# A change to a kernel

A Trainium2 kernel in raw Bass. Each change is traced through the code before it is run; then its result is given, and at the end why.

## The inputs

From the reference program:

~~~python
D_MODEL = 1024
BATCH = 1
SEQ = 256
DEPTH = 2
HEAD_DIM = 64
MOBA_HEADS = 8
MOBA_BLOCK = 256
MOBA_TOPK = 3
SB_HEADS = 8
MLA_HEADS = 8
MLA_Q_LORA = 256
MLA_KV_LORA = 128
MLA_NOPE = 64
MLA_ROPE = 32
MLA_V = 64
MLA_QK = MLA_NOPE + MLA_ROPE
ROPE_THETA = 500000.0
PARTIAL_ROT = HEAD_DIM // 4
Q_BLOCK = 128
D_FF = 2816
N_BRANCH = 3
BRANCH_W = 512
N_SUB = 3
EPS = 1e-6
MOBA_W = MOBA_HEADS * HEAD_DIM
SB_W = SB_HEADS * HEAD_DIM
SPLIT_1 = 3 * MOBA_W
SPLIT_2 = SPLIT_1 + 3 * SB_W
SPLIT_3 = SPLIT_2 + MLA_Q_LORA
SPLIT_4 = SPLIT_3 + MLA_KV_LORA
SPLIT_5 = SPLIT_4 + MLA_ROPE
N_IN = SPLIT_5 + N_BRANCH * D_MODEL
CHUNK = 64
N_MIXERS = 2
N_LAYERS_A = (DEPTH + 1) // 2
N_LAYERS_B = DEPTH // 2
A_HEADS = 8
A_HEAD_DIM = 64
A_V_DIM = 2 * A_HEAD_DIM
T5_BUCKETS = 32
T5_MAX_DIST = 1024
B_HEADS = 16
B_HEAD_DIM = D_MODEL // B_HEADS
LEFT_CHUNKS = 8
BAND = (LEFT_CHUNKS + 1) * CHUNK
MAX_REL = 256
N_EXPERTS = 16
N_GROUPS = 4
E_PER_GROUP = N_EXPERTS // N_GROUPS
TOPK_GROUPS = 1
def setup_inputs(seed=0):
    out = dict(first_inputs(seed))
    for name, value in second_inputs(seed + 1).items():
        if name != "x":
            out[name + "_2"] = value
    return out
def setup_inputs(seed=0):
    import zlib
    import numpy as np
    out = dict(_drawn_inputs(seed))
    spreads = {}
    factors = {'mla_q_norm': 3.23,
     'ada_b_2': 4.241,
     'norm_mix_g_2': 8.0,
     'norm_ffn_g_2': 3.979,
     't5_bias_2': 3.646,
     'a_q_gain_2': 8.0,
     'a_k_gain_2': 8.0,
     'a_lambda_2': 3.836,
     'a_subln_g_2': 8.0,
     'b_q_gain_2': 8.0,
     'b_k_gain_2': 8.0,
     'b_rel_bias_2': 8.0}
    for name, (base, spread) in spreads.items():
        noise = np.random.default_rng([zlib.crc32(name.encode()), seed]).standard_normal(out[name].shape)
        drawn = base * np.exp(spread * noise) if base else spread * noise
        out[name] = __import__('jax').numpy.asarray(drawn.astype(out[name].dtype))
    for name, factor in factors.items():
        out[name] = (out[name] * factor).astype(out[name].dtype)
    return out
~~~

## The kernel

This version passes the check below. Parts that the changes do not touch are left out, as marked.

~~~python
from contextlib import ExitStack
import math
import numpy as np
import concourse.bass as bass
from concourse import mybir
F32 = mybir.dt.float32
F32R = mybir.dt.float32r
ACT = mybir.ActivationFunctionType
ALU = mybir.AluOpType
AX = mybir.AxisListType.X
P = 128
S = 256
NT = S // P
D = 1024
KT = D // P
DEPTH = 2
FF = 2816
HD = 64
NH = 8
# ... lines 20 to 24 left out
EXP, EF = 16, 512
GROUPS = 4
# ... lines 27 to 30 left out
CW = 2048
# ... lines 32 to 34 left out
PER_PAIR = 12
RING = 16
EARLY = (12, 14)
PARTS = 3
HEAD_CHUNKS = 16
NVEC = DEPTH * 9 + DEPTH * 6
SLICES = 3
UC = 2 * SLICES
# ... lines 43 to 49 stand in the diff
PROJ_W = 6 * 512 + QL + KVL + ROPE
MQ, MK = 1536, 2304
BRANCHES = (2, 0, 1)
SLOT_HEADS = 3 * NH
MIX_FILL = ([("J", j, half) for j in range(2, 6) for half in range(2)]
            + [("G", 2, 0, 0), ("G", 2, 0, 1), ("G", 2, 1, 0), ("G", 2, 1, 1), ("G", 0, 0, 0), ("G", 0, 0, 1),
               ("B", 2, 0), ("B", 2, 1), ("G", 0, 1, 0), ("G", 0, 1, 1), ("B", 0, 0), ("B", 0, 1),
               ("G", 1, 0, 0), ("G", 1, 0, 1), ("G", 1, 1, 0), ("G", 1, 1, 1), ("B", 1, 0), ("B", 1, 1)])
# ... lines 58 to 98 left out
        for s, name, half in ((q_turns, "qT", 1), (k_turns, "kT", 1), (y_turns, "yT", 0)):
# ... lines 100 to 138 left out
for _name, _w in (("ada_b", NVEC * KT), ("pre", NSUB * KT), ("post", DEPTH * 3 * KT),
# ... lines 140 to 227 left out
def build(nc, wstream, ada_stream, c_in, xin, const_in, vec_in, bgate_in, lam_in, rbias_in, t5_in, rel_in, rw_in, out):
# ... lines 229 to 243 left out
    with ExitStack() as ctx:
        def sb(name, shape, dt=F32):
            return ctx.enter_context(nc.sbuf_tensor(name, shape, dt))
        def sem(name):
            return ctx.enter_context(nc.semaphore(name))
        stage = sb("stage", [P, STAGES, CW])
        w_at = nc.sbuf_base
        w_hi = sb("w_hi", [P, PARTS, CW], F32R)
        w_lo = sb("w_lo", [P, PARTS, CW], F32R)
# ... lines 253 to 256 left out
        hT_hi = sb("hT_hi", [P, KT, S], F32R)
        hT_lo = sb("hT_lo", [P, KT, S], F32R)
# ... lines 259 to 299 left out
        mod = sb("mod", [P, NVEC, KT])
# ... lines 301 to 311 left out
        rw = sb("rw", [P, KT * EXP])
        rw_hi = sb("rw_hi", [P, KT * EXP], F32R)
        rw_lo = sb("rw_lo", [P, KT * EXP], F32R)
# ... lines 315 to 323 left out
        gu = ctx.enter_context(nc.psum_tensor("gu", [P, 2, 512], F32))
        tr = ctx.enter_context(nc.psum_tensor("tr", [P, 2, 512], F32))
        h_banks = [acc[:, j, :] for j in range(4)] + [gu[:, j, :] for j in range(2)]
# ... lines 327 to 330 left out
        hi_ready = sem("hi_ready")
        pe_used = sem("pe_used")
# ... lines 333 to 375 left out
        first_landed = [sem(f"first_landed{m}") for m in range(NORM_SLICES)]
        ident_ld = sem("ident_ld")
        x_ld = sem("x_ld")
        ada_landed = [sem(f"ada_landed{q}") for q in range(SLICES)]
# ... lines 380 to 399 left out
        gate_out = sem("gate_out")
        gate_in = sem("gate_in")
        gate_rows = nc.dram_tensor("gate_rows", (NSUB, D), F32, kind="Internal").ap()
# ... lines 403 to 407 left out
        def moe_tile(n, n0):
# ... lines 409 to 414 left out
            return w_raw[:, e % 2, (n0 + e // 2) % PARTS, :]
# ... lines 416 to 433 left out
        def _(sp):
            def chunk(n, i=0, rounds=1):
                if not isinstance(i, int) or n >= STAGES:
                    past = any(0 <= n - n0 - 3 * MOE_BLOCKS < STAGES for n0 in moe_first)
                    sp.wait_ge(chunk_ready, n + 1 - (RING if past else STAGES) + STAGES * rounds * i)
                at = bass.ds(n + STAGES * rounds * i, 1)
                sp.dma_start(stage[:, n % STAGES, :], wstream[at].rearrange("a p c -> (a p) c")).then_inc(
                    landed[n % STAGES], 16)
            def ada_slice(unit, q, i=0):
                m = SLICES * unit + q
                if not isinstance(i, int) or m >= SLICES:
                    sp.wait_ge(slice_sum, m + 1 - SLICES + 2 * SLICES * i)
                at = bass.ds(m + 2 * SLICES * i, 1)
                sp.dma_start(ada_stage[:, q, :], ada_stream[at].rearrange("a p c -> (a p) c")).then_inc(
                    ada_landed[q], 16)
            def expert_chunk(n, n0):
                if n - n0 >= RING:
                    sp.wait_ge(chunk_ready, n + 1 - RING)
                elif n - n0 in EARLY:
                    sp.wait_ge(chunk_ready, n0 - HEAD_CHUNKS + STAGES)
                elif n - n0 >= STAGES:
                    sp.wait_ge(pe_used, n0 + PARTS)
                else:
                    sp.wait_ge(chunk_ready, n + 1 - STAGES)
# ... lines 458 to 464 stand in the diff
            def stream(n, end):
                while n < end and any(0 <= n - n0 - 3 * MOE_BLOCKS < STAGES for n0 in moe_first):
                    chunk(n)
                    n += 1
                turns = (end - n) // STAGES
                if turns > 1:
                    with sp.Fori(0, turns) as i:
                        for s in range(STAGES):
                            chunk(n + s, i)
                    n += turns * STAGES
# ... lines 475 to 492 stand in the diff
                if k:
                    sp.wait_ge(x_ready, NT * k)
                    for q in range(SLICES):
                        ada_slice(unit_base[k], q)
                stream(n0 + 8, n0 + 9)
                for q in range(SLICES):
                    if early == 2:
                        ada_slice(unit_base[k] + 1, q)
                    chunk(n0 + 9 + q)
                with sp.Fori(0, 4) as i:
                    for a in range(2):
                        for q in range(SLICES):
                            chunk(n0 + 12 + 3 * a + q, i)
# ... lines 506 to 508 left out
                sp.wait_ge(tr_full, ffn_turns[k])
                gate_spread(k)
                if k in merged_turns:
# ... lines 512 to 515 left out
                    sp.wait_ge(tr_full, turns)
                    gate_spread(k + 1)
            for l, n0 in enumerate(moe_first):
# ... lines 519 to 526 left out
                sp.wait_ge(rs_req, head_means[k])
# ... lines 528 to 533 left out
                sp.wait_ge(tr_full, route_turns[k + 1])
# ... lines 535 to 539 left out
            sp.wait_ge(x_ready, NT * NSUB)
            sp.dma_start(out.rearrange("(t p) d -> p t d", p=P), x[:]).then_inc(st_out, 16)
            sp.wait_ge(st_out, 16)
# ... lines 543 to 581 left out
        def _(act):
            ups = 0
            def hi(n, i=0, rounds=1):
                act.wait_ge(landed[slots[n][0]], 16 * (slots[n][1] + 1) + 16 * rounds * i)
                act.wait_ge(pe_used, n + 1 + STAGES * rounds * i)
                act.activation(w_hi[:, n % PARTS, :], stage[:, n % STAGES, :], ACT.Copy).then_inc(hi_ready, 1)
            def hi_half(n, h):
                if h == 0:
                    act.wait_ge(landed[slots[n][0]], 16 * (slots[n][1] + 1))
                    act.wait_ge(pe_used, n + 1)
                c = slice(h * D, (h + 1) * D)
                ins = act.activation(w_hi[:, n % PARTS, c], stage[:, n % STAGES, c], ACT.Copy)
                ins.then_inc(hi_ready if h else hi_part, 1)
# ... lines 595 to 615 left out
            def mean_square(request, at, halves, parts=None, read=None, full=None):
                if request > 1:
                    act.wait_ge(rs_req, request - 1)
                for h in range(2):
# ... lines 620 to 623 left out
                    ins = act.activation(both[:, h, :], halves[h], ACT.Square, scale=D ** -0.5,
                                         accum_out=ss[:, at + 8 * h:at + 8 * h + 1])
                    if h == 0 and read is not None:
# ... lines 627 to 630 left out
            def gated_square(b, k, t):
                if t:
                    act.wait_ge(pe_used, b["n"] + PARTS)
# ... lines 634 to 646 left out
            def ffn(b, nb, k):
# ... lines 648 to 659 left out
                def silu(g, i=0):
                    act.wait_ge(pe_used, n_b(g) + 1 + PARTS + STAGES * i)
                    if not isinstance(i, int) or g >= 1:
                        act.wait_ge(hid_ready, g0 + g + 2 * i)
                    act.activation(pair[:, 0], gu[:, :, 0:BLK], ACT.Silu).then_inc(sg_ready, 1)
                def n_b(g):
                    return n0 + 1 if g == 0 else n0 + 3 * g
                def turn_hi(g, u, i=0):
                    act.wait_ge(tr_full, u + 1 + 2 * i)
                    if not isinstance(i, int) or g >= 1:
                        act.wait_ge(pe_used, n0 + 3 * g + 1 + 1 + PARTS + STAGES * i)
# ... lines 671 to 686 left out
                act.wait_ge(pe_used, n0 + 1 + PARTS)
                act.activation(end_hi, tr[:, hidden_turn(b["u"], nb - 1) % 2, :], ACT.Copy).then_inc(th_ready, 1)
                ahead(n0 + 3 * nb)
            def moe(b, l):
                n0, u0 = b["n"], b["u"]
                end = n0 + 3 * MOE_BLOCKS
                def silu(p, j):
                    act.wait_ge(chunk_ready, moe_up_at(n0, p, j, 1, 1) + 1)
                    act.activation(both[:, j, 0:BLK], gu[:, j, 0:BLK], ACT.Silu).then_inc(sg_ready, 2)
# ... lines 696 to 702 left out
                def next_high(h):
# ... lines 704 to 707 left out
                    act.activation(w_hi[:, end % PARTS, c], stage[:, end % STAGES, c],
                                   ACT.Copy).then_inc(hi_ready if h else next_hi, 1)
                act.nop().then_inc(hi_ready, 3 * MOE_BLOCKS)
# ... lines 711 to 719 left out
            def moe_dense(b):
                n0, g0, end = b["n"], b["hid"], b["n"] + 3 * MOE_BLOCKS
                l = moe_first.index(n0)
                def silu(g, i=0):
# ... lines 724 to 726 left out
                    act.activation(pair[:, 0], gu[:, :, 0:BLK], ACT.Silu).then_inc(sg_ready, 1)
# ... lines 728 to 733 left out
                act.nop().then_inc(hi_ready, 3 * MOE_BLOCKS)
                act.wait_ge(chunk_ready, end)
                ahead(end)
                if end < n_chunks:
                    act.wait_ge(hi_ready, end + 1)
                    act.nop().then_inc(next_hi, 1)
            def heads(b, hd):
# ... lines 741 to 744 left out
                def used(c):
                    act.wait_ge(pe_used, n0 + c + 1 + PARTS)
# ... lines 747 to 773 left out
                def y_high(half, r):
# ... lines 775 to 783 left out
                    act.activation(hT_hi[:, at:at + 2, :].rearrange("p a s -> p (a s)"), src, ACT.Copy).then_inc(th_ready, 1)
# ... lines 785 to 830 left out
            def two_maps(b):
                n0, m0, f0 = b["n"], b["hu"], b["fo"]
                def used(c):
                    act.wait_ge(pe_used, n0 + c + 1 + PARTS)
# ... lines 835 to 863 left out
                def copy(s_):
                    u = b["u"] + MAP_TR["turn", s_]
                    act.wait_ge(tr_full, u + 1)
                    act.wait_ge(tr_free, u + 2)
                    if s_ >= 2:
                        act.wait_ge(o_full, b["ov"] + s_ - 1)
                    act.activation(probT[:, s_ % 2, :], tr[:, u % 2, 0:384], ACT.Copy).then_inc(tr_free, 1)
# ... lines 871 to 946 left out
            def mixer(b, l):
# ... lines 948 to 951 left out
                def used(c):
                    act.wait_ge(pe_used, n0 + c + 1 + PARTS)
# ... lines 954 to 1073 left out
            for at, (step, b) in enumerate(plan):
                kind = step[0]
                if kind == "norm":
                    k = step[1]
                    chunks = k < 3 * DEPTH or (k - 3 * DEPTH) % 2 == 0
                    def high(r):
                        t, half = (r // 2, r % 2) if k else (r % 2, r // 2)
                        act.wait_ge(tf_ready, b["tf"] + r + 1)
                        act.activation(hT_hi[:, 4 * half:4 * half + 4, t * P:(t + 1) * P],
# ... lines 1083 to 1126 left out
                elif kind == "backT":
                    take_hi(b, 4, hT_hi, True)
# ... lines 1129 to 1132 left out
                elif kind == "route":
                    act.wait_ge(logits_made, step[1] + 1)
                    act.activation(logit_exp, gu[0:EXP, 1, 0:S], ACT.Exp, scale=-1.0).then_inc(th_ready, 1)
# ... lines 1136 to 1141 left out
        def _(dve):
# ... lines 1143 to 1149 left out
            def lo(n, i=0, rounds=1):
                dve.wait_ge(hi_ready, n + 1 + STAGES * rounds * i)
                dve.tensor_tensor(w_lo[:, n % PARTS, :], stage[:, n % STAGES, :], w_hi[:, n % PARTS, :].bitcast(F32),
                                  ALU.subtract).then_inc(chunk_ready, 1)
# ... lines 1154 to 1156 left out
            def next_low(n, h):
                dve.wait_ge(hi_ready, n + 1) if h else dve.wait_ge(next_hi, 1)
                c = slice(h * D, (h + 1) * D)
                dve.tensor_tensor(w_lo[:, n % PARTS, c], stage[:, n % STAGES, c],
                                  w_hi[:, n % PARTS, c].bitcast(F32), ALU.subtract).then_inc(next_lo, 1)
            def lo_half(n, h, parts):
                dve.wait_ge(hi_ready, n + 1) if h else dve.wait_ge(hi_part, parts)
                c = slice(h * D, (h + 1) * D)
                ins = dve.tensor_tensor(w_lo[:, n % PARTS, c], stage[:, n % STAGES, c],
                                        w_hi[:, n % PARTS, c].bitcast(F32), ALU.subtract)
# ... lines 1167 to 1170 left out
            def take_lo(b, rounds, dst_hi, dst_lo, cols=None, width=(512, 512, 512, 512)):
                def rest(r):
                    dve.wait_ge(th_ready, b["th"] + r + 1)
                    w = width[r]
                    src = tf[:, (b["tf"] + r) % 2, 0:w] if cols else tr[:, (b["u"] + r) % 2, 0:w]
                    dve.tensor_tensor(flat(dst_lo[:, 2 * r:2 * r + w // S, :]), src,
                                      flat(dst_hi[:, 2 * r:2 * r + w // S, :]).bitcast(F32),
                                      ALU.subtract).then_inc(tr_free, 1)
                for r in range(rounds):
                    if cols:
# ... lines 1181 to 1188 left out
                        if r:
                            rest(r - 1)
                    else:
                        rest(r)
                if cols:
                    rest(rounds - 1)
            dve.nop().then_inc(tr_free, 2)
            mod_flat = flat(mod[:])
            first_uses = [len(range(q, NORM_SLICES, SLICES)) for q in range(SLICES)]
            mods = mod[:].rearrange("p (k v) c -> p k v c", v=3)
            def ada_column(unit, k, i=0):
# ... lines 1200 to 1202 left out
                w, at = ada_stage[:, q, j * D:(j + 1) * D], UC * unit + k
# ... lines 1204 to 1207 left out
            def first_column(m, j):
                if j == 0:
                    dve.wait_ge(first_landed[m], 16)
                w = first_stage[m][:, j * D:(j + 1) * D]
# ... lines 1212 to 1215 left out
            def ada_bias(at, width, i=0):
                dve.wait_ge(slice_sum, (at + width) // 2 + 2 * SLICES * i)
                base = VEC["ada_b"][0] + at
# ... lines 1219 to 1223 left out
            def side_constants():
                dve.wait_ge(rwhi_ready, 1)
                dve.tensor_tensor(rw_lo[:], rw[:], rw_hi[:].bitcast(F32), ALU.subtract).then_inc(rw_ready, 1)
                lam4 = lam[:].rearrange("p (a b e) -> p a b e", a=2, b=2)
                dots = rope_t[:, 0, :].rearrange("p (a e) -> p a e", a=2)
                own(dve.tensor_tensor(dots, lam4[:, :, 0, :], lam4[:, :, 1, :], ALU.mult))
                dve.tensor_reduce(lam_s[:, 0:2], dots, AX, ALU.add).then_inc(lam_dot, 1)
                dve.wait_ge(lam_exp, 1)
                own(dve.tensor_tensor(lam_s[:, 0:1], lam_s[:, 3:4], lam_s[:, 2:3], ALU.subtract))
# ... lines 1233 to 1240 stand in the diff
            ada_bias(0, 2 * NORM_SLICES)
            def late_gate():
                dve.wait_ge(ld, 16 * N_LD)
                ada_bias(2 * NORM_SLICES, KT)
                dve.wait_ge(ada_done, 2)
                gate = mods[:, 0, 2, :]
                own(dve.scalar_tensor_tensor(gate, gate, 1.0, vec[:, VEC["post"][0]:VEC["post"][0] + KT], ALU.add, ALU.mult))
                own(dve.tensor_scalar(gate, gate, 0.5, None, ALU.mult))
                dve.nop().then_inc(gate_made, 1)
            def factors(k):
                scale, gate = mods[:, k, 1, :], mods[:, k, 2, :]
                def gain(name):
                    return vec[:, VEC[name][0] + k * KT:VEC[name][0] + (k + 1) * KT]
                dve.wait_ge(ada_done, 2 + 4 * k if k else 1)
                ins = dve.scalar_tensor_tensor(scale, scale, 1.0, gain("pre"), ALU.add, ALU.mult)
                if 0 < k < 6:
                    own(dve.scalar_tensor_tensor(gate, gate, 1.0, gain("post"), ALU.add, ALU.mult))
# ... lines 1258 to 1263 left out
            def ffn(b, k, nb):
# ... lines 1265 to 1267 left out
                def silu(g, i=0):
                    dve.wait_ge(sg_ready, g0 + g + 1 + 2 * i)
                    dve.tensor_tensor(hid, sg, gu[:, :, BLK:2 * BLK], ALU.mult).then_inc(hid_ready, 1)
# ... lines 1271 to 1274 left out
                def block_(g, i=0):
                    def add(*columns):
                        for c in columns:
                            if g >= first_block[k]:
                                ada_column(unit_base[k] + g - first_block[k], c, i)
                            elif k == 0 and g == 1:
                                at = 2 * NORM_SLICES + c
                                ada_column(at // UC, at % UC)
                    if g == 2 and k == 0:
                        lo(n0 + 3 * g - 1)
                        for c in (6, 7):
                            ada_column((2 * NORM_SLICES + c) // UC, (2 * NORM_SLICES + c) % UC)
# ... lines 1287 to 1322 left out
            def moe(b, k, l):
                n0, th0 = b["n"], b["th"]
                u0 = b["u"]
                def take(what, dst):
                    u = u0 + MOE_TR[what]
                    dve.wait_ge(tr_full, u + 1)
                    dve.tensor_copy(dst, tr[:, u % 2, 0:dst.shape[-1]]).then_inc(tr_free, 1)
# ... lines 1330 to 1340 left out
                def hidden(p, j):
                    dve.wait_ge(sg_ready, b["hid"] + 2 * (2 * p + j + 1))
                    dve.tensor_tensor(both[:, j, BLK:2 * BLK], both[:, j, 0:BLK], gu[:, j, BLK:2 * BLK],
# ... lines 1344 to 1365 left out
            def moe_dense(b, k):
                n0, g0, u0 = b["n"], b["hid"], b["u"]
                def expert_pair(p, i=0):
                    for g in range(4):
# ... lines 1370 to 1372 left out
                        for t in range(NT):
                            ins = dve.scalar_tensor_tensor(pair[:, 1, t, :], pair[:, 0, t, :], gates[:, t, at],
                                                           gu[:, t, BLK:2 * BLK], ALU.mult, ALU.mult)
# ... lines 1376 to 1383 left out
            def soft_max_in(b, a, mask, scale):
                s = a % 2
                dve.wait_ge(s_full, b["sc"] + a + 1)
                dve.scalar_tensor_tensor(prob[:, s, :], gu[:, s, 0:384], scale, mask,
# ... lines 1388 to 1391 left out
            def rotate(x1, x2, cos, sin, w, o1=None, o2=None):
                shape = x1.shape[1:]
# ... lines 1394 to 1648 left out
            def mixer(b, l):
                n0, m0, f0 = b["n"], b["hu"], b["fo"]
                c0 = 6 * 512
                def copy_turn(what, dst):
                    u = b["u"] + MIX_TR[what]
                    dve.wait_ge(tr_full, u + 1)
                    dve.tensor_copy(dst, tr[0:dst.shape[0], u % 2, :]).then_inc(tr_free, 1)
# ... lines 1656 to 1750 left out
                def take_block(s_, t):
                    kind_, n, half = MIX_BLOCKS[FILL_BLOCK[s_]]
                    blk, c = FILL_BLOCK[s_], MIX_PRE + s_
                    dve.wait_ge(pe_used, n0 + c + 1 + PARTS) if t else dve.wait_ge(half_used, m0 + c - 3)
# ... lines 1755 to 1820 left out
            def residual(k, b, t, after=None):
# ... lines 1822 to 1825 left out
                for h in range(2):
# ... lines 1827 to 1833 left out
                    else:
                        dve.wait_ge(pe_used, b["n"] + PARTS)
# ... lines 1836 to 1851 left out
            for at, (step, b) in enumerate(plan):
                kind = step[0]
                if kind == "norm":
                    k = step[1]
                    def scaled(r):
# ... lines 1857 to 1859 left out
                        for j in range(4):
                            c = 4 * (r % 2 if k else r // 2) + j
                            ins = dve.tensor_scalar(tf[:, (b["tf"] + r) % 2, j * P:(j + 1) * P],
                                                    tr[:, (b["u"] + r) % 2, j * P:(j + 1) * P],
                                                    mod[:, 3 * k + 1, c:c + 1], mod[:, 3 * k, c:c + 1], ALU.mult, ALU.add)
                        ins.then_inc(tf_ready, 1)
                    def rest(r):
                        t, half = (r // 2, r % 2) if k else (r % 2, r // 2)
                        at = (slice(None), slice(4 * half, 4 * half + 4), slice(t * P, (t + 1) * P))
                        dve.wait_ge(th_ready, b["th"] + r + 1)
                        dve.tensor_tensor(hT_lo[at], tf[:, (b["tf"] + r) % 2, :].rearrange("p (c s) -> p c s", c=4),
                                          hT_hi[at].bitcast(F32), ALU.subtract).then_inc(tr_free, 1)
# ... lines 1872 to 1874 left out
                        next_low(b["n"], 1)
                        dve.wait_ge(next_lo, 2)
                        dve.nop().then_inc(chunk_ready, 1)
                    chunks = k < 3 * DEPTH or (k - 3 * DEPTH) % 2 == 0
                    if k and chunks and k < 3 * DEPTH + 2:
                        lo_half(b["n"] + 1, 0, split_norms.index(k) + 1)
                    scaled(0)
# ... lines 1882 to 1895 stand in the diff
                        scaled(1)
                        scaled(2)
                        rest(1)
                        rest(2)
                    else:
                        residual(k - 1, plan[at - 1][1], 1)
                        rest(0)
# ... lines 1903 to 1905 left out
                        rest(1)
                        scaled(2)
                        rest(2)
                    scaled(3)
                    rest(3)
# ... lines 1911 to 1936 left out
                elif kind == "backT":
                    take_lo(b, 4, hT_hi, hT_lo)
# ... lines 1939 to 1942 left out
                elif kind == "route":
# ... lines 1944 to 1949 left out
                    def over(v, w):
                        return v.unsqueeze(2).to_broadcast([P, v.shape[1], w])
# ... lines 1952 to 1997 left out
        def _(pe):
            def mm3(dst, l_hi, l_lo, r_hi, r_lo, start, stop, signal=None):
                ins = pe.matmul(dst, l_hi, r_hi, start=start, stop=False, skip_group_check=True)
                if signal is not None:
                    ins.then_inc(signal, 1)
                pe.matmul(dst, l_hi, r_lo, start=False, stop=False, skip_group_check=True)
                return pe.matmul(dst, l_lo, r_hi, start=False, stop=stop, skip_group_check=True)
            def chunk_wait(n, i=0, rounds=1):
                pe.wait_ge(chunk_ready, n + 1 + STAGES * rounds * i)
# ... lines 2007 to 2014 left out
            def normed(b, part):
                def ready(t):
                    if part == 0:
                        norm_round(b["u"] - 4, b["tf"] - 4, 2 + t, b["src"] - 4)
                    pe.wait_ge(tr_free, b["u"] - 1 + 2 * part + t)
                return ready
            def first_columns(b, dst, width=512):
                for t in range(NT):
                    for part in range(2):
                        r, n = 2 * t + part, b["n"] + part
                        s = n % PARTS
                        if t == 0:
                            chunk_wait(n)
                        pe.wait_ge(th_ready, b["th"] - 3 + r)
                        for k in range(4):
                            lhs = hT_hi[:, 4 * part + k, t * P:(t + 1) * P]
                            for w in (w_hi, w_lo):
                                pe.matmul(dst(t), lhs, w[:, s, k * 512:k * 512 + width], start=r % 2 == 0 and k == 0 and w is w_hi,
                                          stop=False, skip_group_check=True)
                        pe.wait_ge(tr_free, b["u"] - 1 + r)
                        for k in range(4):
                            ins = pe.matmul(dst(t), hT_lo[:, 4 * part + k, t * P:(t + 1) * P],
                                            w_hi[:, s, k * 512:k * 512 + width], start=False, stop=r % 2 == 1 and k == 3,
                                            skip_group_check=True)
                        if t:
                            ins.then_inc(pe_used, 1)
                        if t == 0:
                            norm_round(b["u"] - 4, b["tf"] - 4, 2 + part, b["src"] - 4)
            def columns(n, dst, k0, kts, first, last, width=512, src=(hT_hi, hT_lo), i=0, pitch=512, ready=None,
                        only=range(NT)):
                chunk_wait(n, i)
                s = n % PARTS
                for t in only:
                    if ready:
                        ready(t)
                    for k in range(kts):
                        c = slice(k * pitch, k * pitch + width)
                        lhs = [v[:, k0 + k, t * P:(t + 1) * P] for v in src]
                        ins = mm3(dst(t), lhs[0], lhs[1], w_hi[:, s, c], w_lo[:, s, c], first and k == 0, last and k == kts - 1)
                if t:
                    ins.then_inc(pe_used, 1)
            def last_rows(n, t, lhs):
                s = n % PARTS
                for h in range(2):
                    for k in range(2):
                        l_hi, l_lo = lhs(k, t)
                        c = slice(k * D + h * 512, k * D + (h + 1) * 512)
                        ins = mm3(acc[:, 2 * t + h, :], l_hi, l_lo, w_hi[:, s, c], w_lo[:, s, c], False, k == 1)
# ... lines 2063 to 2065 left out
            def row_part(n, t, ks, lhs, last):
                s = n % PARTS
                for k in ks:
                    l_hi, l_lo = lhs(k, t)
                    for h in range(2):
                        c = slice(k * D + h * 512, k * D + (h + 1) * 512)
                        ins = mm3(acc[:, 2 * t + h, :], l_hi, l_lo, w_hi[:, s, c], w_lo[:, s, c], False, last and k == 1)
                return ins
            def rows(n, lhs, first, last, i=0, rounds=1):
                chunk_wait(n, i, rounds)
                s = n % PARTS
                for t in range(NT):
                    for k in range(2):
                        l_hi, l_lo = lhs(k, t)
                        for h in range(2):
                            c = slice(k * D + h * 512, k * D + (h + 1) * 512)
                            ins = mm3(acc[:, 2 * t + h, :], l_hi, l_lo, w_hi[:, s, c], w_lo[:, s, c],
# ... lines 2083 to 2085 left out
                ins.then_inc(pe_used, 1)
            def merged(r):
                return [tok[:, t, (2 * r + k) * P:(2 * r + k + 1) * P] for k in range(2) for t in range(NT)]
            def high_rows(n, lhs, turned):
                pe.wait_ge(th_ready, turned)
                chunk_wait(n)
                s = n % PARTS
                for t in range(NT):
                    for k in range(2):
                        for h in range(2):
                            c = slice(k * D + h * 512, k * D + (h + 1) * 512)
                            for w in (w_hi, w_lo):
                                pe.matmul(acc[:, 2 * t + h, :], lhs(k, t)[0], w[:, s, c], start=k == 0 and w is w_hi, stop=False,
                                          skip_group_check=True)
            def low_rows(n, lhs):
                s = n % PARTS
                for t in range(NT):
                    for k in range(2):
                        for h in range(2):
                            c = slice(k * D + h * 512, k * D + (h + 1) * 512)
                            ins = pe.matmul(acc[:, 2 * t + h, :], lhs(k, t)[1], w_hi[:, s, c], start=False, stop=False,
                                            skip_group_check=True)
                ins.then_inc(pe_used, 1)
            def turn(u, srcs, i=0, per=0, scaled=None):
                if scaled is None:
# ... lines 2111 to 2113 left out
                for j, src in enumerate(srcs):
                    rows_ = src.shape[-1]
                    ins = pe.transpose(tr[0:rows_, u % 2, j * P:(j + 1) * P], src, ident)
                ins.then_inc(tr_full, 1)
            def ffn(b, nb, k=None):
                peeled, turns = block_order(nb)
                n0, g0 = b["n"], b["hid"]
                def up(n, half, g, i=0, ready=None):
# ... lines 2122 to 2127 stand in the diff
                    turn(hidden_turn(b["u"], g), [hid[:, t, c * P:(c + 1) * P] for c in range(2) for t in range(NT)], i, 2)
                def down(n, g, first=False, last=False, i=0):
                    pe.wait_ge(tr_free, hidden_turn(b["u"], g) + 1 + 2 + 2 * i)
                    rows(n, lambda k, t: tuple(v[:, (2 * k + t) * P:(2 * k + t + 1) * P] for v in (hid_hi, hid_lo)),
                         first, last, i)
                def block_(g, i=0):
                    up(n0 + 3 * g - 1, 0, g, i)
                    turn_hidden(g - 1, i)
                    up(n0 + 3 * g, 1, g, i)
                    down(n0 + 3 * g + 1, g - 1, isinstance(i, int) and g == 1, False, i)
                if k:
                    pe.wait_ge(hid_ready, g0)
# ... lines 2140 to 2146 stand in the diff
                    block_(1 + peeled, i)
                    block_(2 + peeled, i)
                g = nb - 1
                block_(g - 1)
                up(n0 + 3 * g - 1, 0, g)
                turn_hidden(g - 1)
                up(n0 + 3 * g, 1, g)
                def of(hi_part, lo_part):
# ... lines 2155 to 2157 left out
                chunk_wait(prev)
# ... lines 2159 to 2162 left out
                chunk_wait(last)
                last_rows(last, 0, of(end_hi, end_lo))
                row_part(prev, 1, (0, 1), of(hid_hi, hid_lo), False).then_inc(pe_used, 1)
                row_part(last, 1, (0, 1), of(end_hi, end_lo), True).then_inc(pe_used, 1)
            def moe(b, l):
# ... lines 2168 to 2205 left out
                def up(p, j, half):
                    q, n = p // 2, moe_up_at(n0, p, j, half, 0)
                    if half == 0:
                        if p % 2 == 0 and j == 0:
                            taken(("g", q, 1))
                        if p:
                            pe.wait_ge(both_ready, 2 * PAIRS * l + 2 * (p - 1) + j + 1)
                    elif p % 2 == 0 and j == 0:
                        taken(("g", q, 3))
                    for k in range(4):
                        if k % 2 == 0:
                            landed_at(n + k // 2)
                        for e in range(2):
                            rows_, at = slice(SLOTS * e, SLOTS * e + SLOTS), SLOTS * (2 * (p % 2) + e)
                            ins = small_mm(gu[rows_, j, :], got[q % 2][:, 4 * half + k, at:at + SLOTS],
                                           expert_part(n, n0, e, k), half == 0 and k == 0, half == 1 and k == 3)
                            if p and j == 0 and half == 0 and k == 0 and e == 0:
                                ins.then_inc(chunk_ready, 1)
                            elif k % 2 and e:
                                ins.then_inc(chunk_ready, 1)
# ... lines 2226 to 2261 left out
                pe.nop().then_inc(pe_used, 3 * MOE_BLOCKS)
# ... lines 2263 to 2265 left out
                for p in range(PAIRS):
                    up(p, 0, 0)
                    up(p, 0, 1)
                    up(p, 1, 0)
                    turn_hidden(p, 0)
                    up(p, 1, 1)
# ... lines 2272 to 2280 left out
            def moe_dense(b):
# ... lines 2282 to 2284 left out
                def up(p, j, e, i):
                    s_ = 4 * p + 2 * j + e
                    if not isinstance(i, int) or s_:
                        pe.wait_ge(hid_ready, g0 + s_ + 4 * i)
                    for half in range(2):
                        n = moe_up_at(n0, p, j, half, 0)
                        landed_at(n, i)
                        landed_at(n + 1, i)
                        for t in range(NT):
                            for k in range(4):
                                for part in (hT_hi, hT_lo):
                                    lhs = part[:, 4 * half + k, t * P:(t + 1) * P].bitcast(F32)
                                    ins = small_mm(gu[:, t, :], lhs, expert_part(n, n0, e, k),
                                                   half == 0 and k == 0 and part is hT_hi,
                                                   half == 1 and k == 3 and part is hT_lo)
                    ins.then_inc(dense_up, 1)
# ... lines 2301 to 2325 left out
                pe.nop().then_inc(pe_used, 3 * MOE_BLOCKS)
# ... lines 2327 to 2332 left out
            def heads(b, hd):
# ... lines 2334 to 2339 left out
                def half(c, t, dst, k0, first, last):
                    n = n0 + c
                    if t == 0:
                        chunk_wait(n)
# ... lines 2344 to 2358 left out
                def fill(c, t):
# ... lines 2360 to 2370 left out
                    ins.then_inc(pe_used if t else half_used, 1)
# ... lines 2372 to 2441 left out
                half(13, 1, acc[:, 2, :], 0, True, False).then_inc(pe_used, 1)
                copied("yT", 1, 1)
                half(14, 0, acc[:, 1, :], 4, False, True).then_inc(half_used, 1)
                half(14, 1, acc[:, 3, :], 4, False, True).then_inc(pe_used, 1)
                half(15, 0, acc[:, 0, :], 4, False, True).then_inc(half_done, 1)
                half(15, 1, acc[:, 2, :], 4, False, True).then_inc(pe_used, 1)
            def two_maps(b):
# ... lines 2449 to 2453 left out
                def part(c, t, dst, k0, ks, first, last):
                    n = n0 + c
                    chunk_wait(n)
# ... lines 2457 to 2461 left out
                def fill(c, t):
# ... lines 2463 to 2472 left out
                    ins.then_inc(pe_used if t else half_used, 1)
# ... lines 2474 to 2565 left out
                part(13, 1, acc[:, 2, :], 0, range(4), True, False).then_inc(pe_used, 1)
# ... lines 2567 to 2572 left out
                part(14, 1, acc[:, 3, :], 4, range(2, 4), False, True).then_inc(pe_used, 1)
                part(15, 0, acc[:, 0, :], 4, range(4), False, True).then_inc(half_done, 1)
                part(15, 1, acc[:, 2, :], 4, range(4), False, True).then_inc(pe_used, 1)
            def mixer(b, l):
# ... lines 2577 to 2582 left out
                def half(c, t, dst, k0, first, last, src=(hT_hi, hT_lo)):
                    n = n0 + c
                    if t == 0:
                        chunk_wait(n)
# ... lines 2587 to 2590 left out
                    ins.then_inc(pe_used if t else half_used, 1)
                def up_q(t, pair_):
# ... lines 2593 to 2598 left out
                    ins.then_inc(pe_used if t else half_used, 1)
                def up_kv(t, pair_):
# ... lines 2601 to 2605 left out
                    ins.then_inc(pe_used if t else half_used, 1)
# ... lines 2607 to 2617 left out
                chunk_wait(n0 + 4)
                up_q(0, acc[:, 0:2, :])
                up_q(1, gu)
                chunk_wait(n0 + 5)
# ... lines 2622 to 2677 left out
                def suffix(s_):
                    a, sp = s_ - 2 * NH, soft_p[:, s_ % 2, :]
# ... lines 2680 to 2687 left out
                    small_mm(c[:, 128:256], ones, sp[:, 256:384], False, True).then_inc(c_full, 1)
# ... lines 2689 to 2741 left out
            pe.nop().then_inc(pe_used, PARTS)
            pe.wait_ge(ident_ld, 16)
            for step, b in plan:
# ... lines 2745 to 2770 left out
                elif kind == "out":
                    def of(c):
                        return lambda k, t: tuple(v[:, 2 * c + k, t * P:(t + 1) * P] for v in (hT_hi, hT_lo))
# ... lines 2774 to 2780 left out
                    for t in range(NT):
                        for c in range(2, 4):
                            if t == 0:
                                pe.wait_ge(tr_free, b["u"] + c - 1)
                                chunk_wait(b["n"] + c)
# ... lines 2786 to 2789 left out
                            if t:
                                ins.then_inc(pe_used, 1)
                elif kind == "route":
                    pe.wait_ge(rw_ready, 1)
                    for t in range(NT):
                        for k in range(KT):
# ... lines 2796 to 2798 left out
                            ins = mm3(gu[0:EXP, 1, cols], rw_hi[:, e], rw_lo[:, e], hT_hi[:, k, cols], hT_lo[:, k, cols],
                                      k == 0, k == KT - 1)
# ... lines 2801 to 2806 left out
                    for j in range(8):
# ... lines 2808 to 2810 left out
                        for c in range(4):
                            src = (hT_hi, hT_lo)[part][:, 4 * half + c, t * P:(t + 1) * P].bitcast(F32)
# ... lines 2813 to 2823 left out
def constants():
    c = np.zeros((P, N_CONST), np.float32)
    def put(name, v):
        c[:, CONST[name][0]:CONST[name][1]] = np.asarray(v, np.float32).reshape(P, -1)
    r = np.arange(P)
    put("ident", np.eye(P))
    put("ones", np.ones((P, P)))
    put("tri", (r[:, None] >= r[None, :]))
    put("before", (r[:, None] < r[None, :]))
    put("slots", np.tile(r, (P, 1)))
    keep = r[None, :] <= r[:, None]
    put("causal", np.where(np.concatenate([keep, np.ones((P, P), bool), keep], 1), 0.0, -BIG))
    keep = r[:, None] < r[None, :]
    put("strict", np.where(np.concatenate([keep, np.ones((P, P), bool), keep], 1), 0.0, -BIG))
    for name, rot in (("p", ROT), ("m", ROPE)):
        inv = np.power(np.float32(THETA), -np.arange(0, rot, 2, dtype=np.float32) / np.float32(rot)).astype(np.float32)
        ang = np.arange(S, dtype=np.float32)[:, None] * inv[None, :]
        for f, fn in (("cos", np.cos), ("sin", np.sin)):
            put(f"{f}_{name}", fn(ang).astype(np.float32).reshape(NT, P, rot // 2).transpose(1, 0, 2))
    put("rank", np.tile(np.arange(EXP, 0, -1), (P, NT)))
    put("grank", np.tile(np.arange(GROUPS, 0, -1), (P, NT)))
    return c
def bias_windows(a):
    q = np.concatenate([np.broadcast_to(np.arange(P)[:, None], (P, P)), np.broadcast_to(np.arange(P, S)[:, None], (P, S))], 1)
    k = np.concatenate([np.arange(P), np.arange(S)])[None, :]
    rel, shut = k - q, k // BAND_CHUNK > q // BAND_CHUNK
    n = np.abs(rel)
    large = 8 + (np.log(np.maximum(n, 1).astype(np.float32) / np.float32(8)) / math.log(1024 / 8) * 8).astype(np.int32)
    bucket = np.where(rel > 0, 16, 0) + np.where(n < 8, n, np.minimum(large, 15))
    t5, rel_bias = a["t5_bias_2"][bucket].transpose(2, 0, 1).copy(), a["b_rel_bias_2"][0][:, rel + S]
    t5[:, shut] = rel_bias[:, shut] = -BIG
    return t5, rel_bias
def weight_stream(a):
    n_chunks = make_plan()[-1][1]["n"]
    w = np.zeros((n_chunks, P, CW), np.float32)
    at = 0
    def tiles(m, kt, width):
        return m.reshape(kt, P, width).transpose(1, 0, 2)
    def add(block, pitch=None):
        nonlocal at
        kt, width = block.shape[1], block.shape[2]
        pitch = pitch or width
        w[at].reshape(P, CW)[:, :kt * pitch].reshape(P, kt, pitch)[:, :, :width] = block
        at += 1
    def ffn(blocks):
        held = None
        for g, u, d in blocks:
            for half in range(2):
                r = slice(512 * half, 512 * half + 512)
                add(np.concatenate([tiles(g[r], 4, BLK), tiles(u[r], 4, BLK)], 2))
            if held is not None:
                add(held)
            held = tiles(d, 2, D)
# ... lines 2877 to 2881 left out
        for half in range(2):
            add(tiles(m[512 * half:512 * half + 512], 4, width), 512)
    for l in range(DEPTH):
# ... lines 2885 to 2896 left out
        for what in MIX_FILL:
            if what[0] == "J":
                columns(512 * what[1], what[2])
            elif what[0] == "G":
                _, n, half, part = what
                columns(PROJ_W + n * D + half * 512, part)
# ... lines 2903 to 2905 left out
        for c in range(4):
            add(tiles(a["mix_w_out"][l][256 * c:256 * c + 256], 2, D))
        dense_ffn(l, 1)
    for l, which in enumerate("ab"):
# ... lines 2910 to 2913 left out
        for p in range(PAIRS):
            for j in range(2):
                for half in range(2):
                    r, c = slice(512 * half, 512 * half + 512), slice(BLK * j, BLK * j + BLK)
                    pair_ = [np.concatenate([tiles(a["moe_w_gate_2"][l, e][r, c], 4, BLK),
                                             tiles(a["moe_w_up_2"][l, e][r, c], 4, BLK)], 2) for e in (2 * p, 2 * p + 1)]
                    for k in (0, 2):
                        add(np.concatenate([block[:, k:k + 2] for block in pair_], 1))
            for half in range(2):
                pair_ = [tiles(a["moe_w_down_2"][l, e][:, 512 * half:512 * half + 512], 4, 512) for e in (2 * p, 2 * p + 1)]
                for k in (0, 2):
# ... lines 2925 to 2943 stand in the diff
        put(name, np.tile(a[src][0], 2))
    put("subln", a["a_subln_g_2"])
    return v
def kernel(**inputs):
    import concourse.bacc as _bacc
    from concourse.bass_utils import run_bass_kernel_spmd as _run
    a = {k: np.asarray(v) for k, v in inputs.items()}
    t5_win, rel_win = bias_windows(a)
    rw = a["router_w_2"].reshape(KT, P, EXP).transpose(1, 0, 2).reshape(P, KT * EXP)
    arrays = {
        "wstream": weight_stream(a), "ada_stream": modulation_stream(a),
        "c_in": np.stack([np.asarray(a["c"]).reshape(D), np.asarray(a["c_2"]).reshape(D)]), "x_in": a["x"][0], "const_in": constants(), "vec_in": column_vectors(a),
        "bgate_in": a["mix_b_gate"].reshape(DEPTH, 3 * D), "lam_in": a["a_lambda_2"].reshape(4 * HD),
# ... lines 2957 to 2959 left out
    arrays = {k: np.ascontiguousarray(v) for k, v in arrays.items()}
    nc = _bacc.Bacc("TRN2", target_bir_lowering=False, num_devices=1, dynamic_dma_scratch_size=1024)
    aps = [nc.dram_tensor(k, v.shape, mybir.dt.from_np(v.dtype), kind="ExternalInput").ap() for k, v in arrays.items()]
    out = nc.dram_tensor("x_out", (S, D), F32, kind="ExternalOutput").ap()
    build(nc, *aps, out)
    r = _run(nc, [arrays], core_ids=[0])
    return r.results[0]["x_out"].reshape(1, S, D)
~~~

## The check

Each version is built for the chip and then run in the instruction-level simulator with its race detector on. The run must end, and the outputs must be finite and agree with the reference within bounds. A version can fail by a data race, a semaphore race, a deadlock, NaN or inf, wrong values, a read of memory that it has not written, or a refusal by the build. The simulator fills memory that was never written with NaN and refuses most reads of bytes that still belong to an earlier tile.

## Change 1, to the kernel above

~~~diff
--- before.py
+++ after.py
@@ -43,7 +43,7 @@
 UNITS = NVEC * KT // UC
 FIRST_UNITS = 3 * KT // UC
 NORM_SLICES = KT
-FFN_UNITS = {0: 8, 2: 10, 3: 9, 5: 9}
+FFN_UNITS = {0: 9, 2: 9, 3: 9, 5: 9}
 NSUB = DEPTH * 3 + DEPTH * 2
 FFN_BLOCKS = FF // BLK
 MOE_BLOCKS = EXP * EF // BLK
@@ -458,7 +458,7 @@
                 sp.dma_start(moe_tile(n, n0), wstream[n:n + 1].rearrange("a p c -> (a p) c")).then_inc(landed[slots[n][0]], 16)
             def gate_store(k):
                 sp.wait_ge(gate_made, k + 1)
-                sp.dma_start(gate_rows[k].rearrange("(c p) -> p c", p=P), mod[:, 3 * k + 2, :], allow_slow_non_contiguous=True).then_inc(gate_out, 16)
+                sp.dma_start(gate_rows[k].rearrange("(p c) -> p c", p=P), mod[:, 3 * k + 2, :]).then_inc(gate_out, 16)
             def gate_spread(k):
                 sp.wait_ge(gate_out, 16 * (k + 1))
                 sp.dma_start(tok[:, 0, :], gate_rows[k].partition_broadcast(P)).then_inc(gate_in, 16)
@@ -475,18 +475,18 @@
                 for m in range(n, end):
                     chunk(m)
             for m in range(NORM_SLICES):
-                if m == NORM_SLICES - 2:
-                    chunk(0)
                 sp.dma_start(first_stage[m], ada_stream[m:m + 1].rearrange("a p c -> (a p) c")).then_inc(first_landed[m], 16)
+            chunk(0)
             chunk(1)
             sp.dma_start(const[:, P:], const_in[:, P:]).then_inc(ld, 16)
-            for m in range(NORM_SLICES, FIRST_UNITS * SLICES):
-                chunk(m - NORM_SLICES + 2)
+            for m in range(NORM_SLICES, (FIRST_UNITS + 1) * SLICES):
+                if m - NORM_SLICES < 6:
+                    chunk(m - NORM_SLICES + 2)
                 ada_slice(m // SLICES, m % SLICES)
             sp.dma_start(rw[:], rw_in).then_inc(ld, 16)
             sp.dma_start(rbias[:], rbias_in.partition_broadcast(P)).then_inc(ld, 16)
             sp.dma_start(lam[:], lam_in.partition_broadcast(P)).then_inc(ld, 16)
-            n = FIRST_UNITS * SLICES - NORM_SLICES + 2
+            n = 8
             for k, n0 in dense_steps:
                 stream(n, n0 + 8)
                 early = FFN_UNITS[k] - 8
@@ -1233,8 +1233,6 @@
                 own(dve.tensor_scalar(lam_s[:, 0:1], lam_s[:, 0:1], -0.2, None, ALU.add))
             dve.wait_ge(c_ready, 1)
             for m in range(NORM_SLICES):
-                if m == NORM_SLICES - 1:
-                    lo(0)
                 for j in range(2):
                     first_column(m, j)
             dve.wait_ge(vec_ld, 16)
@@ -1882,14 +1880,15 @@
                     if k == 3 * DEPTH + 2:
                         lo_half(b["n"] + 1, 0, split_norms.index(k) + 1)
                     if k == 0:
+                        rest(0)
                         scaled(1)
-                        rest(0)
                         rest(1)
-                        lo(1)
+                        lo(0)
                         scaled(2)
                         scaled(3)
                         rest(2)
                         rest(3)
+                        lo(1)
                         continue
                     if not chunks:
                         rest(0)
@@ -2122,6 +2121,22 @@
                     if half == 0:
                         pe.wait_ge(hid_ready, g0 + g + 2 * i)
                     columns(n, lambda t: gu[:, t, :], 4 * half, 4, half == 0, half == 1, i=i, ready=ready)
+                def high_then_low(n, half, ready):
+                    s = n % PARTS
+                    pe.wait_ge(hi_ready, n + 1)
+                    for t in range(NT):
+                        ready(t)
+                        for k in range(4):
+                            for v in (hT_hi, hT_lo):
+                                pe.matmul(gu[:, t, :], v[:, 4 * half + k, t * P:(t + 1) * P], w_hi[:, s, k * 512:(k + 1) * 512],
+                                          start=half == 0 and k == 0 and v is hT_hi, stop=False, skip_group_check=True)
+                    chunk_wait(n)
+                    for t in range(NT):
+                        for k in range(4):
+                            ins = pe.matmul(gu[:, t, :], hT_hi[:, 4 * half + k, t * P:(t + 1) * P],
+                                            w_lo[:, s, k * 512:(k + 1) * 512], start=False, stop=half == 1 and k == 3,
+                                            skip_group_check=True)
+                    ins.then_inc(pe_used, 1)
                 def turn_hidden(g, i=0):
                     hid = pair[:, 1]
                     pe.wait_ge(hid_ready, g0 + g + 1 + 2 * i)
@@ -2140,7 +2155,7 @@
                     first_columns(b, lambda t: gu[:, t, :])
                 else:
                     for half in range(2):
-                        up(n0 + half, half, 0, ready=normed(b, half))
+                        high_then_low(n0 + half, half, normed(b, half))
                 for g in range(1, 1 + peeled):
                     block_(g)
                 with pe.Fori(0, turns - 1) as i:
@@ -2925,19 +2940,27 @@
                     add(np.concatenate([block[:, k:k + 2] for block in pair_], 1))
     assert at == n_chunks, (at, n_chunks)
     return w
+def gate_layout(v):
+    return v.reshape((P, KT) + v.shape[1:]).swapaxes(0, 1).reshape(v.shape)
 def modulation_stream(a):
     w = np.concatenate([a[name][l] for name in ("ada_w", "ada_w_2") for l in range(DEPTH)], 1)
-    w = w.T.reshape(UNITS * SLICES, 2, P, D).transpose(0, 2, 1, 3)
+    w = w.T.reshape(NVEC, D, D).copy()
+    for v in range(2, NVEC, 3):
+        w[v] = gate_layout(w[v])
+    w = w.reshape(UNITS * SLICES, 2, P, D).transpose(0, 2, 1, 3)
     return w.reshape(UNITS * SLICES, P, 2 * D)
 def column_vectors(a):
     v = np.zeros((P, N_VEC), np.float32)
     def put(name, *parts):
         cols = np.concatenate([np.asarray(p).reshape(-1, P).T for p in parts], 1)
         v[:, VEC[name][0]:VEC[name][1]] = cols
-    put("ada_b", a["ada_b"], a["ada_b_2"])
+    ada_b = np.concatenate([np.asarray(a[name]).reshape(-1) for name in ("ada_b", "ada_b_2")]).reshape(NVEC, D).copy()
+    for i in range(2, NVEC, 3):
+        ada_b[i] = gate_layout(ada_b[i])
+    put("ada_b", ada_b)
     second = [p for l in range(DEPTH) for p in (a["norm_mix_g_2"][l], a["norm_ffn_g_2"][l])]
     put("pre", a["norm_pre"], *second)
-    put("post", a["norm_post"])
+    put("post", *[gate_layout(g) for g in np.asarray(a["norm_post"]).reshape(-1, D)])
     put("q_norm", a["mla_q_norm"])
     put("kv_norm", a["mla_kv_norm"])
     for name, src in (("a_q", "a_q_gain_2"), ("a_k", "a_k_gain_2"), ("b_q", "b_q_gain_2"), ("b_k", "b_k_gain_2")):
~~~

### Trace

1. Hunks in the diff's order.
 - `FFN_UNITS`: k=0 goes from 8 to 9, k=2 from 10 to 9. It feeds `unit_base`, `first_block` and `early`.
 - `gate_store`: the DRAM view changes from `(c p)` to `(p c)`, and the slow flag goes.
 - SP preamble: `chunk(0)` moves after the eight first slices. Slices 12 to 14 and chunks 6 and 7 join the preamble, and `n = 8`.
 - DVE: `lo(0)` leaves the column loop. Norm 0 now runs rest(0), scaled(1), rest(1), lo(0), scaled(2), scaled(3), rest(2), rest(3), lo(1).
 - PE: `high_then_low` replaces `up` for block 0 in the branch without k. It touches `gu`, `hi_ready`, `chunk_ready` and `pe_used`.
 - Host: `gate_layout` is applied to the gate rows of the modulation weights, `ada_b` and `post`.

2. Unit count. NVEC = 18 + 12 = 30, KT = 8, UC = 6, so UNITS = 40. FIRST_UNITS = 24/6 = 4. Old total: 4+8+10+9+9 = 40. New total: 4+9+9+9+9 = 40. The FFN has 2816/256 = 11 blocks if BLK is 256. For k=0, units 0 to 3 are the first ones, unit 4 is new in the preamble, and `Fori(0, 4)` with two units a trip carries eight more. That makes nine, and `early` = 1. For k=2, `early` falls to 1, so the `early == 2` branch is never taken. One unit comes from `if k:` and eight from the loop. The loop's ada lines (506 to 508) are left out. k=3 and k=5 already use 9. The printed totals close.

3. Could the new preamble deadlock SP? `ada_slice` waits `slice_sum >= m - 2`. Slices 0 to 7 come from the first columns. m=8, 9, 10 wait 6, 7, 8; m=11 waits 9; m=12 waits 10; m=13 waits 11; m=14 waits 12. Slice 8 is columns 16 and 17. FFN block 1 sums columns 16 to 21 (`at = 2 * NORM_SLICES + c`), giving slice_sum 11. Block 2 sums 22 and 23, giving 12.
 Chunks 2 to 5 precede the wait of m=11. Block 1 uses chunks 2, 3 and 4 (`n0 + 3 * g - 1` onward), all issued. Chunk 6 precedes the wait of m=12 and chunk 7 that of m=13; both of those waits are met by block 1.
 In block 2 the columns 22 and 23 follow `lo(n0 + 3 * g - 1)` = lo(5), and chunk 5 is issued. m=14 is then released. Chunk 8 is first needed by block 3, after m=14. The stream closes.

4. Do chunks 6 and 7 overwrite live stage slots? With six stages, chunk 6 waits chunk_ready >= 1 and chunk 7 waits >= 2. lo(0) and lo(1) read slots 0 and 1 and give those increments, after `hi_ready` covered ACT's reads. The second landing on `landed[0]` therefore cannot meet hi(0)'s wait of 16. The ada slots behave alike: slice 12 reuses q=0 only after slice 9 is summed (slice_sum >= 10), so one semaphore never has two DMAs in flight. The Trainium skill warns of such sharing; the wait excludes it here.

5. The small loads `rw`, `rbias` and `lam` now follow m=14, so `ld` becomes full only after slice_sum 12; before, 9 sufficed. Could a waiter on `ld` precede that? `late_gate` waits `ld`, then calls `ada_bias(2 * NORM_SLICES, KT)`, which waits slice_sum >= (16+8)/2 = 12. DVE itself supplies those sums, so in program order it must stand after columns 22 and 23, and `ld` is reachable there. ACT's making of `rw_hi` and the call of `side_constants` are left out, so their place is not settled by print.

6. DVE columns for k=0. If `first_block[0]` is 11-9 = 2, then g=1 takes the `elif` for columns 16 to 21, and g=2 takes columns 22 and 23 explicitly, then `add` for unit 4. Slice order is kept. Whether every `add` of block 2 lies outside the special branch is in lines 1287 onward, left out. k=3 and k=5 show the shape for nine units, but without that branch. This remains a residual risk.

7. Norm 0 order on DVE. rest(0) waits `th_ready`, given by ACT's high(0), which needs only scaled(0)'s `tf_ready`. No cycle with scaled(1). scaled(2) rewrites tf slot 0 after rest(0), and rest(0) has waited on ACT's read. scaled(3) rewrites slot 1 after rest(1). lo(0) needs hi(0), which the old lo(0) needed even earlier; lo(1) likewise moved only later. Increments of `chunk_ready` stay 0 then 1.

8. PE against that order. Half 0 waits hi_ready >= 1. `ready(0)` issues norm round 2 and waits tr_free >= 3 if b["u"] is 4: two initial plus rest(0). `ready(1)` issues round 3 and waits 4, which is rest(1). For k=0 rounds 0 and 1 are half 0 of both tokens, so hT is complete for these matmuls. Only then comes `chunk_wait(0)`, and lo(0) follows rest(1) without needing PE's matmuls. scaled(2) and scaled(3) get rounds 2 and 3, already issued. Half 1 waits hi_ready 2, tr_free 5 and 6, then chunk_ready 2; lo(1) follows rest(3). No cycle.

9. Accumulation in `high_then_low`. Start is set once per t, at half 0, k 0, hT_hi. gu[:, 0] and gu[:, 1] are 512 fp32 each, one bank apiece, so the second start does not clear the first group's bits; the Trainium skill's PSUM page limits clearing to the output's bank. The products are hi·w_hi, lo·w_hi and hi·w_lo, the same three as `mm3`. Stop falls at half 1, k 3. `pe_used` rises once per chunk, on the last matmul. With the initial 3 it reaches 5, which is ACT's silu wait n0+1+1+PARTS for g=0. w_hi and w_lo are both released after the last use, and TensorE matmuls complete in order. The dropped hid_ready wait was >= g0 + 0; as k=0 is the first FFN, g0 should be 0 and nothing is lost.

10. Gate values. `gate_store` puts mod[p, 3k+2, c] at row element 8p+c. `gate_layout` reshapes to [p, c] = v[8p+c], swaps, and flattens so that position c·128+p holds v[8p+c]. The stream and `put` lay position c·128+p at partition p, column c. The row gets the true order. Weights, `ada_b` and `post` all get this layout, so the fused (gate+1)·post matches element by element. Gate vectors are indices 2, 5, ..., 29, as in `mods` with v=2. `pre` multiplies scale only and stays unpermuted. Per-layer widths 9D and 6D concatenate to 30 rows in both arrays. Both DMA sides now have a contiguous last run of eight, so dropping the flag is legal.

11. Aliasing of `first_stage` is not printed. The change moves lo(0) later and issues `chunk(0)` later. Chunks 6 and 7 and slices 12 to 14 write only buffers guarded in step 4.

12. Forecast: no fault follows from the printed lines. The riskiest access is PE's early read of `w_hi` before lo, closed by `pe.wait_ge(hi_ready, n + 1)`, with `w_lo` closed by `chunk_wait(n)`. What remains is a possible deadlock if an unseen line waits `ld` before slice_sum 12 or skips unit 4 columns in block 2.

Verdict before the run: it passes the check (chance of passing: 75 in 100).

### Result

The version passed the check.

## Why change 1 passed

A near version deadlocked:

~~~text
DeadlockException: Deadlock detected!
simulate(): machine quiescent with 29 timeline(s) still parked — deadlock:
  core 0 I-1286: parked on SemWait { wait: SyncWait { sync_type: semaphore, id: 127, ant_name: Some("rs_req"), wait_mode: sem_ge_imm, wait_value: Some(3), wait_reg: None }, receive_overhead_ns: 35 }
  core 0 I-1517: parked on SemWait { wait: SyncWait { sync_type: semaphore, id: 121, ant_name: Some("tr_full"), wait_mode: sem_ge_imm, wait_value: Some(6), wait_reg: None }, receive_overhead_ns: 4 }
[cut]
~~~

From that version to this one:

~~~diff
--- before.py
+++ after.py
@@ -480,11 +480,12 @@
             chunk(1)
             sp.dma_start(const[:, P:], const_in[:, P:]).then_inc(ld, 16)
-            for m in range(NORM_SLICES, FIRST_UNITS * SLICES):
-                chunk(m - NORM_SLICES + 2)
+            for m in range(NORM_SLICES, (FIRST_UNITS + 1) * SLICES):
+                if m - NORM_SLICES < 6:
+                    chunk(m - NORM_SLICES + 2)
                 ada_slice(m // SLICES, m % SLICES)
             sp.dma_start(rw[:], rw_in).then_inc(ld, 16)
             sp.dma_start(rbias[:], rbias_in.partition_broadcast(P)).then_inc(ld, 16)
             sp.dma_start(lam[:], lam_in.partition_broadcast(P)).then_inc(ld, 16)
-            n = FIRST_UNITS * SLICES - NORM_SLICES + 2
+            n = 8
             for k, n0 in dense_steps:
                 stream(n, n0 + 8)
~~~

The easiest break is the schedule of the ada slices. With `FFN_UNITS[0]` = 9, `early = FFN_UNITS[k] - 8` is 1. For k=0, `if k:` and `early == 2` are both skipped, so neither issues unit 4, slices 12 to 14. `range(NORM_SLICES, (FIRST_UNITS + 1) * SLICES)` is 8 to 14 and supplies them.

The near version's `range(NORM_SLICES, FIRST_UNITS * SLICES)` is 8 to 11. If the left-out loop lines then start at unit 5, its first slice, 15, needs `slice_sum` >= 13, which needs slice 12 summed, and slice 12 never arrives. DVE, SP and their dependents stall.

The printed waits, `rs_req` >= 3 and `tr_full` >= 6, are likely downstream. If the FFN's turns start at 4, turn 5 (the hidden values of block 1) is what lifts `tr_full` to 6, close to the block where DVE would miss slice 12. The cut message does not name the ada wait.

Order also holds. Slice 14 waits `slice_sum` >= 12, which blocks 1 and 2 reach with chunks 2 to 5, all issued before it. `if m - NORM_SLICES < 6` adds chunks 6 and 7, and `n = 8` keeps `stream` from repeating them. The rule, that each slice summed must be issued once before its wait, comes from the code.

On a chip. No chip run of this version is shown, and a pass in the simulator leaves that open.

The trace in hindsight. Steps 2 and 3 decided it: step 2 counts unit 4 in the preamble plus eight in the loop, and step 3 shows slices 12 to 14 waiting on sums 10, 11 and 12, all reachable. The near run shows that this supply matters, although step 12 named the early `w_hi` read as riskiest. Steps 2, 5, 6 and 11 rested partly on left-out lines, and step 9 took `g0` as 0. The pass settles, for the simulator only, the doubts about waiters on `ld` and unit 4's columns in block 2.

To carry over. When a table moves a unit of streamed work between phases, list which issue statement now loads each slice, and check that its wait is reachable before the consumer needs it.
